# A change to a kernel

A Trainium2 kernel in Tile. Each change is traced through the code before it is run; then its result is given, and at the end why.

## The inputs

From the reference program:

~~~python
D_MODEL = 1024
BATCH = 1
SEQ = 256
DEPTH = 2
GRID_W = 64
NA_HEADS = 4
NA_HEAD_DIM = 64
NA_KH = 8
NA_KW = 16
NA_QB = 16
MLA_HEADS = 4
MLA_Q_LORA = 256
MLA_KV_LORA = 128
MLA_NOPE = 64
MLA_ROPE = 32
MLA_V = 64
GQA_HEADS = 8
GQA_KV_HEADS = 2
GQA_HEAD_DIM = 64
N_BRANCHES = 3
FFN_HIDDEN = -(-8 * D_MODEL // (3 * 256)) * 256
Q_BLOCK = 128
ROPE_THETA = 10000.0
AXIAL_THETA = 10000.0
NORM_EPS = 1e-6
N_MOD = 6
kernel_name = "hybrid_na_mla_gqa_encoder"
_drawn_inputs = setup_inputs
def setup_inputs(seed: int = 0) -> dict:
    key = jax.random.key(seed)
    ks = jax.random.split(key, 24)
    f32 = jnp.float32
    def w(k, shape, fan_in):
        return jax.random.normal(k, shape, f32) * fan_in ** -0.5
    def gain(k, shape):
        return 1.0 + 0.02 * jax.random.normal(k, shape, f32)
    L, D = DEPTH, D_MODEL
    return {
        "x": jax.random.normal(ks[0], (BATCH, SEQ, D), f32),
        "c": jax.random.normal(ks[1], (BATCH, D), f32),
        "ada_w": w(ks[2], (L, D, N_MOD * D), D),
        "ada_b": 0.02 * jax.random.normal(ks[3], (L, N_MOD * D), f32),
        "norm_mix_g": gain(ks[4], (L, D)),
        "norm_ffn_g": gain(ks[5], (L, D)),
        "w_in": w(ks[6], (L, D, _in_cols()), D),
        "na_rpb": 0.1 * jax.random.normal(ks[7], (L, NA_HEADS, 2 * NA_KH - 1, 2 * NA_KW - 1), f32),
        "mla_q_norm_g": gain(ks[8], (L, MLA_Q_LORA)),
        "mla_kv_norm_g": gain(ks[9], (L, MLA_KV_LORA)),
        "mla_w_uq": w(ks[10], (L, MLA_Q_LORA, MLA_HEADS * (MLA_NOPE + MLA_ROPE)), MLA_Q_LORA),
        "mla_w_ukv": w(ks[11], (L, MLA_KV_LORA, MLA_HEADS * (MLA_NOPE + MLA_V)), MLA_KV_LORA),
        "gqa_q_norm_g": gain(ks[12], (L, GQA_HEAD_DIM)),
        "gqa_k_norm_g": gain(ks[13], (L, GQA_HEAD_DIM)),
        "w_br_na": w(ks[14], (L, NA_HEADS * NA_HEAD_DIM, D), NA_HEADS * NA_HEAD_DIM),
        "w_br_mla": w(ks[15], (L, MLA_HEADS * MLA_V, D), MLA_HEADS * MLA_V),
        "w_br_gqa": w(ks[16], (L, GQA_HEADS * GQA_HEAD_DIM, D), GQA_HEADS * GQA_HEAD_DIM),
        "w_out": w(ks[17], (L, D, D), D),
        "ffn_w_gate_up": w(ks[18], (L, D, 2 * FFN_HIDDEN), D),
        "ffn_w_down": w(ks[19], (L, FFN_HIDDEN, D), FFN_HIDDEN),
        "final_norm_g": gain(ks[20], (D,)),
    }
def setup_inputs(seed=0):
    import zlib
    import numpy as np
    out = dict(_drawn_inputs(seed))
    spreads = {}
    factors = {'norm_mix_g': 6.47,
     'norm_ffn_g': 3.02,
     'na_rpb': 4.574,
     'mla_q_norm_g': 8.0,
     'mla_kv_norm_g': 8.0,
     'gqa_q_norm_g': 8.0,
     'gqa_k_norm_g': 8.0,
     'final_norm_g': 2.969}
    for name, (base, spread) in spreads.items():
        noise = np.random.default_rng([zlib.crc32(name.encode()), seed]).standard_normal(out[name].shape)
        drawn = base * np.exp(spread * noise) if base else spread * noise
        out[name] = __import__('jax').numpy.asarray(drawn.astype(out[name].dtype))
    for name, factor in factors.items():
        out[name] = (out[name] * factor).astype(out[name].dtype)
    return out
~~~

## The kernel

This version passes the check below.

~~~python
from contextlib import ExitStack
import numpy as np
import concourse.bass as bass
import concourse.tile as tile
from concourse import mybir
from concourse._compat import with_exitstack
F32 = mybir.dt.float32
F32R = mybir.dt.float32r
AF = mybir.ActivationFunctionType
ALU = mybir.AluOpType
AX = mybir.AxisListType
P = 128
L = 2
S = 256
D = 1024
NT = S // P
KC = D // P
W = 64
EPS = 1e-6
NEG = -3.0e38
FF = 2816
FFC = FF // P
LAG = 4
DC = 8
DEF = 8
DH = 10
DM = 4
DO = 2
DG = 4
DN = 3
@with_exitstack
def encoder_kernel(ctx: ExitStack, tc: tile.TileContext, x, consts, cols, rows, ada_b, rpb, ada_w, w_in,
                   w_uq, w_ukv, w_na, w_mla, w_gqa, w_out, w_gu, w_dn, fng, out):
    nc = tc.nc
    cpool = ctx.enter_context(tc.tile_pool(name="cpool", bufs=1))
    act = ctx.enter_context(tc.tile_pool(name="act", bufs=2))
    rawp = ctx.enter_context(tc.tile_pool(name="rawp", bufs=6))
    spl = ctx.enter_context(tc.tile_pool(name="spl", bufs=6))
    s4p = ctx.enter_context(tc.tile_pool(name="s4p", bufs=11))
    s2p = ctx.enter_context(tc.tile_pool(name="s2p", bufs=2))
    tmp = ctx.enter_context(tc.tile_pool(name="tmp", bufs=6))
    ppl = ctx.enter_context(tc.tile_pool(name="ppl", bufs=4))
    modp = ctx.enter_context(tc.tile_pool(name="modp", bufs=2))
    smp = ctx.enter_context(tc.tile_pool(name="smp", bufs=4))
    psmm = ctx.enter_context(tc.tile_pool(name="psmm", bufs=4, space=bass.MemoryType.PSUM))
    pstp = ctx.enter_context(tc.tile_pool(name="pstp", bufs=3, space=bass.MemoryType.PSUM))
    pso = ctx.enter_context(tc.tile_pool(name="pso", bufs=1, space=bass.MemoryType.PSUM))
    uid = [0]
    def nm(s):
        uid[0] += 1
        return f"{s}_{uid[0]}"
    def t4(shape, dtype=F32):
        return s4p.tile(shape, dtype, tag="s4", name=nm("s4"))
    def t2(shape, dtype=F32):
        return tmp.tile(shape, dtype, tag="tm", name=nm("tm"))
    def sm(n):
        return smp.tile([P, n], F32, tag=f"sm{n}", name=nm("sm"))
    def tpb():
        return pstp.tile([P, 512], F32, tag="tp", name=nm("tp"))
    x_sb = cpool.tile([P, NT, D], F32, name="x_sb")
    NCOL = cols.shape[1]
    cols_sb = cpool.tile([P, NCOL], F32, name="cols_sb")
    nc.sync.dma_start(cols_sb, cols)
    NCON = consts.shape[1]
    con = cpool.tile([P, NCON], F32, name="con")
    nc.sync.dma_start(con, consts)
    o = 0
    axC = con[:, o:o + 128].rearrange("p (t d) -> p t d", t=NT); o += 128
    axS = con[:, o:o + 128].rearrange("p (t d) -> p t d", t=NT); o += 128
    mlC = con[:, o:o + 64].rearrange("p (t d) -> p t d", t=NT); o += 64
    mlS = con[:, o:o + 64].rearrange("p (t d) -> p t d", t=NT); o += 64
    mask = con[:, o:o + 64]; o += 64
    ident = con[:, o:o + P]; o += P
    ones = cpool.tile([P, 1], F32, name="ones")
    nc.vector.memset(ones, 1.0)
    onesr = cpool.tile([P, P], F32R, name="onesr")
    nc.vector.tensor_copy(onesr, ones.to_broadcast([P, P]))
    nhalf = cpool.tile([P, 8], F32, name="nhalf")
    nc.vector.memset(nhalf, -0.5)
    sc = cpool.tile([P, KC], F32, name="sc")
    nc.scalar.activation(sc, cols_sb[:, 0:KC], AF.Silu)
    def colp(l, kind, j0, n):
        base = KC + l * 64 + {"b": 0, "gm": 48, "gf": 56}[kind]
        return cols_sb[:, base + j0: base + j0 + n]
    def rstd_of(ms, n):
        r = sm(n)
        nc.gpsimd.tensor_tensor(out=r, in0=ms, in1=nhalf[:, 0:n], op=ALU.pow)
        return r
    mods = {}
    def col_mod(l, m, j0, n, acc):
        if (l, m) not in mods:
            mods[(l, m)] = modp.tile([P, KC], F32, tag=f"c{m}", name=nm("cm"))
        dst = mods[(l, m)][:, j0:j0 + n]
        ps = tpb()
        pv = ps.rearrange("p (j q) -> p j q", j=4)
        for j in range(n):
            nc.tensor.transpose(pv[:, j, :], acc[:, j * P:(j + 1) * P], ident)
        red = sm(4)[:, 0:n]
        nc.vector.tensor_reduce(out=red, in_=pv[:, 0:n, :], op=ALU.add, axis=AX.X)
        bcol = colp(l, "b", m * KC + j0, n)
        if m in (1, 4):
            r2 = sm(4)[:, 0:n]
            nc.vector.tensor_tensor(out=r2, in0=red, in1=bcol, op=ALU.add)
            g = colp(l, "gm" if m == 1 else "gf", j0, n)
            nc.vector.scalar_tensor_tensor(out=dst, in0=r2, scalar=1.0, in1=g, op0=ALU.add, op1=ALU.mult)
        else:
            nc.vector.tensor_tensor(out=dst, in0=red, in1=bcol, op=ALU.add)
    def ada_acc(acc, raw, kc0, nk):
        for j in range(nk):
            kc = kc0 + j
            if kc == 0:
                nc.vector.tensor_scalar_mul(acc, raw[:, j, :], sc[:, 0:1])
            else:
                nc.vector.scalar_tensor_tensor(out=acc, in0=raw[:, j, :], scalar=sc[:, kc:kc + 1], in1=acc,
                                               op0=ALU.mult, op1=ALU.add)
    def ada_quarter_load(l, m, q):
        c0 = m * D + q * 256
        raws = []
        for u in range(2):
            raw = t4([P, 4, 256])
            nc.sync.dma_start(raw, ada_w[l, u * 512:(u + 1) * 512, c0:c0 + 256].rearrange("(k p) n -> p k n", p=P))
            raws.append(raw)
        return raws
    def ada_quarter(l, m, q, raws):
        if m == 1 or q >= 1:
            acc = modp.tile([P, 512], F32, tag="acc", name=nm("acc"))[:, 0:256]
            for u in range(2):
                ada_acc(acc, raws[u], 4 * u, 4)
            col_mod(l, m, q * 2, 2, acc)
        else:
            if (l, m) not in mods:
                mods[(l, m)] = modp.tile([P, KC], F32, tag=f"c{m}", name=nm("cm"))
            ps = tpb()
            for kc in range(KC):
                nc.tensor.matmul(ps[0:1, 0:256], sc[:, kc:kc + 1], raws[kc // 4][:, kc % 4, :], start=(kc == 0),
                                 stop=(kc == KC - 1))
            row = smp.tile([1, 256], F32, tag="row", name=nm("row"), bufs=1)
            nc.scalar.copy(row, ps[0:1, 0:256])
            pc = tpb()
            for j in range(2):
                nc.tensor.matmul(pc[:, j:j + 1], row[0:1, j * P:(j + 1) * P], ones[0:1, 0:1], start=True, stop=True)
            nc.vector.tensor_tensor(out=mods[(l, m)][:, q * 2:q * 2 + 2], in0=pc[:, 0:2],
                                    in1=colp(l, "b", m * KC + q * 2, 2), op=ALU.add)
    def ada_units(l, m, hf, row):
        st = {}
        def unit(u):
            def go():
                if u == 0:
                    st["acc"] = modp.tile([P, 512], F32, tag="acc", name=nm("acc"))
                raw = rawp.tile([P, 2, 512], F32, tag="raw", name=nm("raw"))
                c0 = m * D + hf * 512
                nc.sync.dma_start(raw, ada_w[l, u * 256:(u + 1) * 256, c0:c0 + 512].rearrange("(k p) n -> p k n", p=P))
                ada_acc(st["acc"], raw, 2 * u, 2)
                if u == 3:
                    fin()
            return go
        def fin():
            acc = st["acc"]
            if not row:
                later(DG, lambda: col_mod(l, m, hf * 4, 4, acc))
                return
            if hf == 0:
                mods[(l, m)] = modp.tile([P, D], F32, tag="G", name=nm("G"), bufs=1)
            bb = t2([P, 512])
            c0 = m * D + hf * 512
            nc.sync.dma_start(bb, ada_b[l, c0:c0 + 512].partition_broadcast(P))
            ah, al = t2([P, 512], F32R), t2([P, 512], F32R)
            split_to(ah, al, acc)
            def b_():
                ps = tpb()
                nc.tensor.matmul(ps, onesr, ah, start=True, stop=False)
                nc.tensor.matmul(ps, onesr, al, start=False, stop=True)
                nc.vector.tensor_tensor(out=mods[(l, m)][:, hf * 512:(hf + 1) * 512], in0=ps, in1=bb, op=ALU.add)
            later(DG, b_)
        return [unit(u) for u in range(4)]
    def act_tiles():
        return (act.tile([P, KC, S], F32R, tag="hi", name=nm("hi")),
                act.tile([P, KC, S], F32R, tag="lo", name=nm("lo")))
    def split_to(hi_ap, lo_ap, src):
        nc.scalar.copy(hi_ap, src)
        nc.vector.tensor_tensor(out=lo_ap, in0=src, in1=hi_ap.bitcast(F32), op=ALU.subtract)
    def sumsq(t, hf, ss):
        junk = t2([P, 512])
        nc.scalar.activation(junk, x_sb[:, t, hf * 512:(hf + 1) * 512], AF.Square, scale=1.0 / 32.0,
                             accum_out=ss[:, hf:hf + 1])
    def x_rstd(t, ss):
        ms = sm(1)
        nc.gpsimd.tensor_scalar(out=ms, in0=ss[:, 0:1], scalar1=ss[:, 1:2], scalar2=EPS, op0=ALU.add, op1=ALU.add)
        return rstd_of(ms, 1)
    def x_scaled(t, r, hf):
        xs = t2([P, 512])
        nc.vector.tensor_scalar_mul(xs, x_sb[:, t, hf * 512:(hf + 1) * 512], r)
        return xs
    def transposed(xs):
        ps = tpb()
        pv = ps.rearrange("p (j q) -> p j q", j=4)
        for j in range(4):
            nc.tensor.transpose(pv[:, j, :], xs[:, j * P:(j + 1) * P], ident)
        return pv
    def modulate(t, kc0, n, xT, A, B, hT):
        full = t2([P, 512])
        fv = full.rearrange("p (j q) -> p j q", j=4)
        for j in range(n + 1):
            if j < n:
                kc = kc0 + j
                nc.scalar.activation(fv[:, j, :], xT[:, j, :], AF.Identity, scale=A[:, kc:kc + 1], bias=B[:, kc:kc + 1])
            if j >= 1:
                kc = kc0 + j - 1
                split_to(hT[0][:, kc, t * P:(t + 1) * P], hT[1][:, kc, t * P:(t + 1) * P], fv[:, j - 1, :])
    def norm(t, ss, A, B, hT):
        r = x_rstd(t, ss)
        xs = [x_scaled(t, r, hf) for hf in range(2)]
        def b_():
            for hf in range(2):
                modulate(t, hf * 4, 4, transposed(xs[hf]), A, B, hT)
        later(DN, b_)
    items = []
    def add(srcs, nk, n, mm, post=None, pre=()):
        items.append(dict(srcs=srcs, nk=nk, n=n, mm=mm, post=post, pre=list(pre)))
        return items[-1]
    def load_split(it):
        nk, n = it["nk"], it["n"]
        raw = rawp.tile([P, 2, 512], F32, tag="raw", name=nm("raw"))
        c = 0
        for src in it["srcs"]:
            w = src.shape[1]
            nc.sync.dma_start(raw[:, 0:nk, c:c + w], src.rearrange("(k p) n -> p k n", p=P))
            c += w
        hi = spl.tile([P, 2, 512], F32R, tag="whi", name=nm("whi"))
        lo = spl.tile([P, 2, 512], F32R, tag="wlo", name=nm("wlo"))
        split_to(hi[:, 0:nk, 0:n], lo[:, 0:nk, 0:n], raw[:, 0:nk, 0:n])
        it["w"] = (hi, lo)
    def group(units_src, nkc, n, lhs, post, kc0=0, pres=None):
        ps = {}
        nu = (nkc + 1) // 2
        for u in range(nu):
            nk = min(2, nkc - 2 * u)
            def mm(t, it, u=u, nk=nk):
                if u == 0:
                    ps[t] = psmm.tile([P, 512], F32, tag="mm", name=nm("mm"))
                hi, lo = it["w"]
                for j in range(nk):
                    kc = 2 * u + j
                    first, last = kc == 0, kc == nkc - 1
                    nc.tensor.matmul(ps[t][:, 0:n], lhs(t, 0, kc), hi[:, j, 0:n], start=first, stop=False)
                    nc.tensor.matmul(ps[t][:, 0:n], lhs(t, 0, kc), lo[:, j, 0:n], start=False, stop=False)
                    nc.tensor.matmul(ps[t][:, 0:n], lhs(t, 1, kc), hi[:, j, 0:n], start=False, stop=last)
            pf = None
            if u == nu - 1:
                pf = lambda t: post(t, ps[t])
            add(units_src(u), nk, n, mm, pf)
    def lhs_of(T, off=0):
        return lambda t, part, kc: T[part][:, off + kc, t * P:(t + 1) * P]
    def kslice(w2d, c0, n):
        return lambda u: [w2d[u * 256:(u + 1) * 256, c0:c0 + n]]
    side = {}
    flush = set()
    cur = [0]
    deferred = []
    def later(k, fn):
        deferred.append((cur[0] + k, fn))
    def run_due(now):
        due = [f for d, f in deferred if d <= now]
        deferred[:] = [(d, f) for d, f in deferred if d > now]
        for f in due:
            f()
    def at(i, fn):
        side.setdefault(i, []).append(fn)
    ssn = {}
    def new_ss(key):
        ssn[key] = {t: smp.tile([P, 2], F32, tag="ss", name=nm("ss")) for t in range(NT)}
        return ssn[key]
    state = {}
    def layer(l):
        st = state.setdefault(l, {})
        if "hT" not in st:
            st["hT"] = None
        i0 = len(items)
        def params():
            rw = cpool.tile([P, 512], F32, tag="rw", name=nm("rw"))
            nc.sync.dma_start(rw, rows[l].partition_broadcast(P))
            st["rw"] = rw
            for nme, g0 in (("q", 384), ("k", 448)):
                gC = cpool.tile([P, NT, 64], F32, tag=f"gC{nme}", name=nm("gC"))
                gS = cpool.tile([P, NT, 64], F32, tag=f"gS{nme}", name=nm("gS"))
                g = rw[:, g0:g0 + 64]
                nc.gpsimd.tensor_tensor(out=gC, in0=axC, in1=g.unsqueeze(1).to_broadcast([P, NT, 64]), op=ALU.mult)
                gSv = gS.rearrange("p t (a b i) -> p t a b i", a=2, b=2)
                axv = axS.rearrange("p t (a b i) -> p t a b i", a=2, b=2)
                gv = g.rearrange("p (a b i) -> p a b i", a=2, b=2)
                for t in range(NT):
                    for b in range(2):
                        nc.gpsimd.tensor_tensor(out=gSv[:, t, :, b, :], in0=axv[:, t, :, b, :], in1=gv[:, :, 1 - b, :],
                                                op=ALU.mult)
                st["gC" + nme], st["gS" + nme] = gC, gS
            st["ml_s"] = smp.tile([P, NT, 2], F32, tag="mls", name=nm("mls"))
            st["kpe"] = cpool.tile([P, NT, 32], F32, tag="kpe", name=nm("kpe"))
            st["rq"] = cpool.tile([P, NT, 8], F32, tag="rq", name=nm("rq"))
        def na_bias():
            st["bias"] = []
            for t in range(NT):
                hk = t4([P, 16, W])
                for r in range(2):
                    base = rpb[l, 2 * t + r]
                    src = bass.AP(tensor=base.tensor, offset=base.offset, ap=[[1, W], [127, 16], [1, W]])
                    nc.sync.dma_start(hk[r * W:(r + 1) * W], src)
                b = t4([P, 16, W])
                rev = bass.AP(tensor=hk.tensor, offset=hk.offset + W - 1, ap=[list(hk.ap[0]), [W, 16], [-1, W]])
                for h in range(4):
                    nc.gpsimd.tensor_tensor(out=b[:, 4 * h:4 * h + 4, :], in0=rev[:, 4 * h:4 * h + 4, :],
                                            in1=mask.unsqueeze(1).to_broadcast([P, 4, W]), op=ALU.add)
                st["bias"].append(b)
        def lazy(key, shape):
            if key not in st:
                st[key] = t4(shape)
            return st[key]
        win = w_in[l]
        def post_g1(t, ps):
            c = t2([P, 416])
            nc.scalar.copy(c, ps[:, 0:416])
            junk = t2([P, 512])
            s = sm(2)
            nc.scalar.activation(junk[:, 0:256], c[:, 0:256], AF.Square, scale=1.0 / 16.0, accum_out=s[:, 0:1])
            nc.scalar.activation(junk[:, 256:384], c[:, 256:384], AF.Square, scale=float(128.0 ** -0.5),
                                 accum_out=s[:, 1:2])
            ms = sm(2)
            nc.vector.tensor_scalar_add(ms, s, EPS)
            r = rstd_of(ms, 2)
            rw = st["rw"]
            cn = t2([P, 384])
            nc.vector.scalar_tensor_tensor(out=cn[:, 0:256], in0=c[:, 0:256], scalar=r[:, 0:1], in1=rw[:, 0:256],
                                           op0=ALU.mult, op1=ALU.mult)
            nc.vector.scalar_tensor_tensor(out=cn[:, 256:384], in0=c[:, 256:384], scalar=r[:, 1:2], in1=rw[:, 256:384],
                                           op0=ALU.mult, op1=ALU.mult)
            def b_():
                tpt = tpb()
                tv = tpt.rearrange("p (j q) -> p j q", j=4)
                for j in range(3):
                    nc.tensor.transpose(tv[:, j, :], cn[:, j * P:(j + 1) * P], ident)
                cT = t4([P, 2, 3, P], F32R)
                st.setdefault("cT", {})[t] = cT
                split_to(cT[:, 0], cT[:, 1], tv[:, 0:3, :])
                kr = c[:, 384:416]
                kpe = st["kpe"][:, t, :]
                a = sm(32)
                nc.gpsimd.tensor_tensor(out=a, in0=kr, in1=mlC[:, t, :], op=ALU.mult)
                b = sm(32)
                for h in range(2):
                    nc.gpsimd.tensor_tensor(out=b[:, h * 16:(h + 1) * 16], in0=kr[:, (1 - h) * 16:(2 - h) * 16],
                                            in1=mlS[:, t, h * 16:(h + 1) * 16], op=ALU.mult)
                nc.gpsimd.tensor_tensor(out=kpe, in0=a, in1=b, op=ALU.add)
            later(DC, b_)
        def post_ga(t, ps):
            q = t2([P, 512])
            nc.scalar.copy(q, ps)
            def b_():
                tpt = tpb()
                tv = tpt.rearrange("p (j q) -> p j q", j=4)
                for j in range(4):
                    nc.tensor.transpose(tv[:, j, :], q[:, j * P:(j + 1) * P], ident)
                nc.scalar.copy(lazy("qkT", [P, 4, S])[:, :, t * P:(t + 1) * P], tv)
            later(DEF, b_)
        def rope64(dst, tmpv, xin, C, Sg, H):
            xv = xin.rearrange("p (h d) -> p h d", h=H)
            nc.vector.tensor_tensor(out=dst.rearrange("p (h d) -> p h d", h=H), in0=xv,
                                    in1=C.unsqueeze(1).to_broadcast([P, H, 64]), op=ALU.mult)
            x5 = xin.rearrange("p (h a b i) -> p h a b i", h=H, a=2, b=2)
            t5 = tmpv.rearrange("p (h a b i) -> p h a b i", h=H, a=2, b=2)
            s4 = Sg.rearrange("p (a b i) -> p a b i", a=2, b=2)
            for b in range(2):
                nc.vector.tensor_tensor(out=t5[:, :, :, b, :], in0=x5[:, :, :, 1 - b, :],
                                        in1=s4[:, :, b, :].unsqueeze(1).to_broadcast([P, H, 2, 16]), op=ALU.mult)
            nc.vector.tensor_tensor(out=dst, in0=dst, in1=tmpv, op=ALU.add)
        def post_gc(t, ps):
            g = lazy("gcv", [P, NT, 512])[:, t, :]
            nc.scalar.copy(g, ps)
            k = g[:, 256:384]
            junk = t2([P, 512])
            nc.scalar.activation(junk[:, 0:128], k, AF.Square, scale=0.125)
            ssk = sm(2)
            nc.vector.tensor_reduce(out=ssk, in_=junk[:, 0:128].rearrange("p (h d) -> p h d", h=2), op=ALU.add, axis=AX.X)
            ms = sm(2)
            nc.vector.tensor_scalar_add(ms, ssk, EPS)
            r = rstd_of(ms, 2)
            rt = t2([P, 512])
            rope64(rt[:, 0:128], rt[:, 128:256], k, st["gCk"][:, t, :], st["gSk"][:, t, :], 2)
            kd = rt[:, 256:512].rearrange("p (h u d) -> p h u d", h=2, u=2)
            for u in range(2):
                nc.vector.tensor_tensor(out=kd[:, :, u, :], in0=rt[:, 0:128].rearrange("p (h d) -> p h d", h=2),
                                        in1=r.unsqueeze(2).to_broadcast([P, 2, 64]), op=ALU.mult)
            def b_():
                tpt = tpb()
                tv = tpt.rearrange("p (j q) -> p j q", j=4)
                for j in range(2):
                    nc.tensor.transpose(tv[:, j, :], rt[:, 256 + j * P:256 + (j + 1) * P], ident)
                if t == 0:
                    st["kcT"] = s2p.tile([P, 2, S], F32, tag="s2", name=nm("kcT"))
                nc.scalar.copy(st["kcT"][:, :, t * P:(t + 1) * P], tv[:, 0:2, :])
            later(DEF, b_)
        def post_gd(t, ps):
            q = t2([P, 512])
            nc.scalar.copy(q, ps)
            a = t2([P, 512])
            nc.scalar.activation(a, q, AF.Square, scale=0.125)
            ssq = sm(8)
            nc.vector.tensor_reduce(out=ssq, in_=a.rearrange("p (h d) -> p h d", h=8), op=ALU.add, axis=AX.X)
            ms = sm(8)
            nc.vector.tensor_scalar_add(ms, ssq, EPS)
            r = rstd_of(ms, 8)
            nc.gpsimd.tensor_scalar_mul(st["rq"][:, t, :], r, 0.125)
            rt = t2([P, 512])
            rope64(rt, a, q, st["gCq"][:, t, :], st["gSq"][:, t, :], 8)
            def b_():
                tpt = tpb()
                tv = tpt.rearrange("p (j q) -> p j q", j=4)
                for j in range(4):
                    nc.tensor.transpose(tv[:, j, :], rt[:, j * P:(j + 1) * P], ident)
                nc.scalar.copy(lazy("qcT", [P, 4, S])[:, :, t * P:(t + 1) * P], tv)
            later(DEF, b_)
        def heads_T(src, dst, t):
            tpt = tpb()
            tv = tpt.rearrange("p (j q) -> p j q", j=4)
            for h in range(4):
                nc.tensor.transpose(tv[0:96, h, :], src[:, h * 96:(h + 1) * 96], ident)
            nc.scalar.copy(dst[0:96, :, t * P:(t + 1) * P], tv[0:96, :, :])
        def post_uq(t, ps):
            q = t2([P, 384])
            nc.scalar.copy(q, ps[:, 0:384])
            qv = q.rearrange("p (h d) -> p h d", h=4)
            pe = qv[:, :, 64:96]
            a = t2([P, 2, 4, 32])
            nc.vector.tensor_tensor(out=a[:, 0], in0=pe, in1=mlC[:, t, :].unsqueeze(1).to_broadcast([P, 4, 32]),
                                    op=ALU.mult)
            for b in range(2):
                nc.vector.tensor_tensor(out=a[:, 1, :, b * 16:(b + 1) * 16], in0=pe[:, :, (1 - b) * 16:(2 - b) * 16],
                                        in1=mlS[:, t, b * 16:(b + 1) * 16].unsqueeze(1).to_broadcast([P, 4, 16]),
                                        op=ALU.mult)
            nc.vector.tensor_tensor(out=pe, in0=a[:, 0], in1=a[:, 1], op=ALU.add)
            later(DEF, lambda: heads_T(q, lazy("qmT", [P, 4, S]), t))
        def post_ukv(t, ps):
            pv = ps.rearrange("p (h u d) -> p h u d", h=4, u=2)
            if t == 0:
                st["vb"] = s2p.tile([P, NT, 256], F32, tag="s2", name=nm("vb"))
            k = t2([P, 384])
            kv = k.rearrange("p (h d) -> p h d", h=4)
            nc.scalar.copy(st["vb"][:, t, :].rearrange("p (h d) -> p h d", h=4), pv[:, :, 1, :])
            nc.scalar.copy(kv[:, :, 0:64], pv[:, :, 0, :])
            nc.vector.tensor_copy(kv[:, :, 64:96], st["kpe"][:, t, :].unsqueeze(1).to_broadcast([P, 4, 32]))
            later(DEF, lambda: heads_T(k, lazy("kmT", [P, 4, S]), t))
        hlhs = lambda t, part, kc: st["hT"][part][:, kc, t * P:(t + 1) * P]
        clhs = lambda off: (lambda t, part, kc: st["cT"][t][:, part, off + kc, :])
        group(kslice(win, 768, 416), 8, 416, hlhs, post_g1)
        group(kslice(win, 0, 512), 8, 512, hlhs, post_ga)
        iGC = len(items)
        group(lambda u: [win[u * 256:(u + 1) * 256, 512:768], win[u * 256:(u + 1) * 256, 1696:1952]], 8, 512, hlhs,
              post_gc)
        if l == 0:
            a, b = items[i0:i0 + 4], items[i0 + 4:i0 + 8]
            items[i0:i0 + 8] = [v for ab in zip(a, b) for v in ab]
        group(lambda u: [w_uq[l]], 2, 384, clhs(0), post_uq)
        group(lambda u: [w_ukv[l]], 1, 512, clhs(2), post_ukv)
        iGD = len(items)
        group(kslice(win, 1184, 512), 8, 512, hlhs, post_gd)
        iG = len(items)
        st["gate"] = {}
        def post_gate(gi):
            def f(t, ps):
                if t == 0:
                    st["gate"][gi] = t4([P, NT, 512])
                nc.scalar.activation(st["gate"][gi][:, t, :], ps, AF.Tanh, scale=0.5)
            return f
        for gi in range(6):
            group(kslice(win, 1952 + gi * 512, 512), 8, 512, hlhs, post_gate(gi))
        iB = len(items)
        def attn_head(branch, h):
            d = {}
            hs = h % 4
            def s1():
                if branch == "na":
                    r0 = (h % 2) * 64
                    rows_ = slice(r0, r0 + 64)
                    q = lambda t: st["qkT"][rows_, h // 2, t * P:(t + 1) * P]
                    k = st["qkT"][rows_, 2 + h // 2, :]
                elif branch == "mla":
                    q = lambda t: st["qmT"][0:96, h, t * P:(t + 1) * P]
                    k = st["kmT"][0:96, h, :]
                else:
                    r0 = (h % 2) * 64
                    rows_ = slice(r0, r0 + 64)
                    q = lambda t: st["qcT"][rows_, h // 2, t * P:(t + 1) * P]
                    k = st["kcT"][rows_, h // 4, :]
                sp = tpb()
                sv = sp.rearrange("p (t k) -> p t k", t=NT)
                for t in range(NT):
                    nc.tensor.matmul(sv[:, t, :], q(t), k, start=True, stop=True)
                pt = ppl.tile([P, NT, S], F32, tag="pp", name=nm("P"))
                src = sv
                if branch == "na":
                    for t in range(NT):
                        nc.vector.scalar_tensor_tensor(
                            out=pt[:, t, :], in0=sv[:, t, :], scalar=0.125,
                            in1=st["bias"][t].rearrange("p (h r) c -> p h (r c)", h=4)[:, h, :],
                            op0=ALU.mult, op1=ALU.add)
                    src = pt
                mx = sm(2)
                nc.vector.tensor_reduce(out=mx, in_=src, op=ALU.max, axis=AX.X, negate=True)
                scale = [1.0, 1.0]
                nb = mx
                if branch == "mla":
                    scale = [float(96.0 ** -0.5)] * 2
                    nb = sm(2)
                    nc.vector.tensor_scalar_mul(nb, mx, scale[0])
                elif branch == "gqa":
                    scale = [st["rq"][:, t, h:h + 1] for t in range(NT)]
                    nb = sm(2)
                    nc.vector.tensor_tensor(out=nb, in0=mx, in1=st["rq"][:, :, h], op=ALU.mult)
                if hs == 0:
                    st["rs"] = smp.tile([P, NT, 4], F32, tag="rs", name=nm("rs"))
                d["rs"] = st["rs"]
                for t in range(NT):
                    nc.scalar.activation(pt[:, t, :], src[:, t, :], AF.Exp, bias=nb[:, t:t + 1], scale=scale[t],
                                         accum_out=d["rs"][:, t, hs:hs + 1])
                d["pt"] = pt
            def s2():
                tp_ = tpb()
                tv = tp_.rearrange("p (k q) -> p k q", k=NT)
                for k in range(NT):
                    for t in range(NT):
                        nc.tensor.transpose(tv[:, k, t * P:(t + 1) * P], d["pt"][:, t, k * P:(k + 1) * P], ident)
                ptT = ppl.tile([P, NT, S], F32, tag="pp", name=nm("PT"))
                if h % 2 == 0:
                    nc.vector.tensor_copy(ptT, tv)
                else:
                    nc.scalar.copy(ptT, tv)
                d["ptT"] = ptT
            def s3():
                ptT = d["ptT"]
                if hs == 0:
                    st["o"] = pso.tile([P, 512], F32, tag="o", name=nm("o"))
                ov = st["o"].rearrange("p (t h d) -> p t h d", t=NT, h=4)
                for t in range(NT):
                    for k in range(NT):
                        if branch == "na":
                            v = st["gcv"][:, k, h * 64:(h + 1) * 64]
                        elif branch == "mla":
                            v = st["vb"][:, k, h * 64:(h + 1) * 64]
                        else:
                            v = st["gcv"][:, k, 384 + (h // 4) * 64:384 + (h // 4 + 1) * 64]
                        nc.tensor.matmul(ov[:, t, hs, :], ptT[:, k, t * P:(t + 1) * P], v, start=(k == 0),
                                         stop=(k == NT - 1))
                if hs == 3:
                    rc = smp.tile([P, NT, 4], F32, tag="rc", name=nm("rc"))
                    nc.vector.reciprocal(rc, d["rs"])
                    on = t2([P, 512])
                    nv = on.rearrange("p (t h d) -> p t h d", t=NT, h=4)
                    nc.vector.tensor_tensor(out=nv, in0=ov, in1=rc.unsqueeze(3).to_broadcast([P, NT, 4, 64]), op=ALU.mult)
                    if st.get("oT") is None:
                        st["oT"] = act_tiles()
                    def b_():
                        tp2 = tpb()
                        t2v = tp2.rearrange("p (j q) -> p j q", j=2)
                        for j in range(2):
                            for t in range(NT):
                                nc.tensor.transpose(t2v[:, j, t * P:(t + 1) * P],
                                                    on[:, t * 256 + j * P:t * 256 + (j + 1) * P], ident)
                        c0 = {"na": 0, "mla": 2, "gqa": 4 + 2 * (h // 4)}[branch]
                        split_to(st["oT"][0][:, c0:c0 + 2, :], st["oT"][1][:, c0:c0 + 2, :], t2v)
                    later(DO, b_)
            return s1, s2, s3
        tasks = [attn_head("na", h) for h in range(4)] + [attn_head("mla", h) for h in range(4)] \
            + [attn_head("gqa", h) for h in range(8)]
        s = iG
        span = (iB - 2) - s
        seq = []
        for i in range(len(tasks) + 2):
            for stage in range(3):
                if 0 <= i - stage < len(tasks):
                    seq.append(tasks[i - stage][stage])
        for i, f in enumerate(seq):
            at(s + (i * span) // len(seq), f)
        flush.add(i0)
        at(i0, params)
        at(i0 + 8, na_bias)
        st["m"] = {}
        def post_br(bi, cg):
            def f(t, ps):
                g = st["gate"][bi * 2 + cg][:, t, :]
                if bi == 0:
                    m = t2([P, 512])
                    st["m"][t] = m
                    nc.vector.scalar_tensor_tensor(out=m, in0=g, scalar=1.0, in1=ps, op0=ALU.add, op1=ALU.mult)
                    return
                m = st["m"][t]
                y = t2([P, 512])
                nc.vector.scalar_tensor_tensor(out=y, in0=g, scalar=1.0, in1=ps, op0=ALU.add, op1=ALU.mult)
                nc.gpsimd.tensor_tensor(out=m, in0=m, in1=y, op=ALU.add)
                if bi == 2:
                    if st.get("mT") is None:
                        st["mT"] = act_tiles()
                    def b_():
                        tpt = tpb()
                        tv = tpt.rearrange("p (j q) -> p j q", j=4)
                        for j in range(4):
                            nc.tensor.transpose(tv[:, j, :], m[:, j * P:(j + 1) * P], ident)
                        hi = st["mT"][0][:, cg * 4:cg * 4 + 4, t * P:(t + 1) * P]
                        lo = st["mT"][1][:, cg * 4:cg * 4 + 4, t * P:(t + 1) * P]
                        nc.scalar.mul(hi, tv, 0.5)
                        nc.vector.scalar_tensor_tensor(out=lo, in0=tv, scalar=0.5, in1=hi.bitcast(F32), op0=ALU.mult,
                                                       op1=ALU.subtract)
                    later(DM, b_)
            return f
        olhs = lambda off: (lambda t, part, kc: st["oT"][part][:, off + kc, t * P:(t + 1) * P])
        for cg in range(2):
            for bi, (wt, nk, off) in enumerate(((w_na[l], 2, 0), (w_mla[l], 2, 2), (w_gqa[l], 4, 4))):
                group(kslice(wt, cg * 512, 512), nk, 512, olhs(off), post_br(bi, cg))
        iO = len(items)
        flush.add(iO)
        def post_res(key, m, after):
            def f_(cg):
                def f(t, ps):
                    G = mods[(l, m)][:, cg * 512:(cg + 1) * 512]
                    xa = x_sb[:, t, cg * 512:(cg + 1) * 512]
                    y = t2([P, 512])
                    nc.vector.tensor_tensor(out=y, in0=ps, in1=G, op=ALU.mult)
                    nc.vector.tensor_tensor(out=xa, in0=xa, in1=y, op=ALU.add)
                    if key not in ssn:
                        new_ss(key)
                    sumsq(t, cg, ssn[key][t])
                    if cg == 1:
                        after(t)
                return f
            return f_
        def after_mix(t):
            if t == 0:
                st["h2T"] = act_tiles()
            norm(t, ssn[(l, "f")][t], mods[(l, 4)], mods[(l, 3)], st["h2T"])
        mlhs = lambda t, part, kc: st["mT"][part][:, kc, t * P:(t + 1) * P]
        pr = post_res((l, "f"), 2, after_mix)
        for cg in range(2):
            group(kslice(w_out[l], cg * 512, 512), 8, 512, mlhs, pr(cg))
        iF = len(items)
        flush.add(iF)
        st["hid"] = {}
        st["sg"] = {}
        flhs = lambda t, part, kc: st["h2T"][part][:, kc, t * P:(t + 1) * P]
        def hid_out(gi, n, t, sgv, up):
            hd = t2([P, 512])
            nc.vector.tensor_tensor(out=hd[:, 0:n], in0=sgv, in1=up, op=ALU.mult)
            nj = n // P
            def b_():
                tpt = tpb()
                tv = tpt.rearrange("p (j q) -> p j q", j=4)
                for j in range(nj):
                    nc.tensor.transpose(tv[:, j, :], hd[:, j * P:(j + 1) * P], ident)
                ht = t4([P, 2, 4, P], F32R)
                st["hid"][(gi, t)] = ht
                split_to(ht[:, 0, 0:nj], ht[:, 1, 0:nj], tv[:, 0:nj])
            later(DH, b_)
        def post_gt(gi):
            def f(t, ps):
                sg = t2([P, 512])
                nc.scalar.activation(sg, ps, AF.Silu)
                st["sg"][(gi, t)] = sg
            return f
        def post_up(gi):
            return lambda t, ps: hid_out(gi, 512, t, st["sg"][(gi, t)], ps)
        def post_last(t, ps):
            sg = t2([P, 512])
            nc.scalar.activation(sg[:, 0:256], ps[:, 0:256], AF.Silu)
            hid_out(5, 256, t, sg[:, 0:256], ps[:, 256:512])
        wg = w_gu[l]
        for gi in range(5):
            group(kslice(wg, gi * 512, 512), 8, 512, flhs, post_gt(gi))
            group(kslice(wg, FF + gi * 512, 512), 8, 512, flhs, post_up(gi))
        group(lambda u: [wg[u * 256:(u + 1) * 256, 2560:2816], wg[u * 256:(u + 1) * 256, FF + 2560:FF + 2816]], 8, 512,
              flhs, post_last)
        iD = len(items)
        def after_ffn(t):
            if l + 1 < L:
                s_ = state.setdefault(l + 1, {"hT": None})
                if t == 0:
                    s_["hT"] = act_tiles()
                norm(t, ssn[(l, "n")][t], mods[(l + 1, 1)], mods[(l + 1, 0)], s_["hT"])
            else:
                r = x_rstd(t, ssn[(l, "n")][t])
                for hf in range(2):
                    y = t2([P, 512])
                    nc.vector.scalar_tensor_tensor(out=y, in0=x_sb[:, t, hf * 512:(hf + 1) * 512], scalar=r,
                                                   in1=state["fng"][:, hf * 512:(hf + 1) * 512], op0=ALU.mult,
                                                   op1=ALU.mult)
                    nc.sync.dma_start(out[t * P:(t + 1) * P, hf * 512:(hf + 1) * 512], y)
        dlhs = lambda t, part, kc: st["hid"][(kc // 4, t)][:, part, kc % 4, :]
        pr2 = post_res((l, "n"), 5, after_ffn)
        for cg in range(2):
            group(kslice(w_dn[l], cg * 512, 512), FFC, 512, dlhs, pr2(cg))
        iE = len(items)
        def spread(units, a, b):
            n = len(units)
            for i, f in enumerate(units):
                at(a + (i * (b - a)) // n, f)
        spread([f for m, row in ((2, True), (4, False), (3, False)) for hf in range(2) for f in ada_units(l, m, hf, row)],
               i0 + 24, iB + 4)
        un = [f for hf in range(2) for f in ada_units(l, 5, hf, True)]
        if l + 1 < L:
            un += [f for m in (1, 0) for hf in range(2) for f in ada_units(l + 1, m, hf, False)]
        else:
            def load_fng():
                f = t4([P, D])
                nc.sync.dma_start(f, fng.partition_broadcast(P))
                state["fng"] = f
            at(iF + 30, load_fng)
        spread(un, iF + 10, iD)
    state[0] = {"hT": None}
    ss0 = new_ss((0, "m"))
    for l in range(L):
        layer(l)
    xT0 = {}
    rawq = {}
    def first_a():
        rawq[(1, 0)] = ada_quarter_load(0, 1, 0)
        for t in range(NT):
            nc.sync.dma_start(x_sb[:, t, :], x[t * P:(t + 1) * P, :])
        rawq[(0, 0)] = ada_quarter_load(0, 0, 0)
        for t in range(NT):
            for hf in range(2):
                sumsq(t, hf, ss0[t])
            r = x_rstd(t, ss0[t])
            for hf in range(2):
                xT0[(t, hf)] = ppl.tile([P, 4, P], F32, tag="pp", name=nm("xT"))
                nc.scalar.copy(xT0[(t, hf)], transposed(x_scaled(t, r, hf)))
        state[0]["hT"] = act_tiles()
    def first_q(q):
        for m in (1, 0):
            ada_quarter(0, m, q, rawq[(m, q)] if q == 0 else ada_quarter_load(0, m, q))
        for t in range(NT):
            modulate(t, 2 * q, 2, xT0[(t, q // 2)][:, (q % 2) * 2:(q % 2) * 2 + 2, :], mods[(0, 1)], mods[(0, 0)], state[0]["hT"])
    def run_mm(t, i):
        it = items[i]
        it["mm"](t, it)
        if it["post"]:
            it["post"](t)
    def step(t, i):
        run_due(cur[0])
        run_mm(t, i)
        cur[0] += 1
    pend = []
    for i, it in enumerate(items):
        if i in flush:
            while pend:
                step(1, pend.pop(0))
        if i == 0:
            first_a()
            first_q(0)
        if i < 6 and i % 2 == 0:
            first_q(i // 2 + 1)
        for f in side.get(i, ()):
            f()
        load_split(it)
        if len(pend) >= LAG:
            step(1, pend.pop(0))
        step(0, i)
        pend.append(i)
        if i < 8:
            step(1, pend.pop(0))
    while pend:
        step(1, pend.pop(0))
    run_due(10 ** 9)
def _tables():
    f = np.float32
    t = np.arange(S)
    pos_t, pos_r, pos_c = t.astype(f), (t // W).astype(f), (t % W).astype(f)
    def cs(pos):
        half = 16
        inv = f(1.0) / (f(10000.0) ** (np.arange(half, dtype=f) / f(half)))
        ang = (pos[:, None] * inv[None, :]).astype(f)
        c, s = np.cos(ang).astype(f), np.sin(ang).astype(f)
        return np.concatenate([c, c], 1), np.concatenate([-s, s], 1)
    rC, rS = cs(pos_r)
    cC, cS = cs(pos_c)
    mC, mS = cs(pos_t)
    axC, axS = np.concatenate([rC, cC], 1), np.concatenate([rS, cS], 1)
    def tok(a):
        return a.reshape(NT, P, -1).transpose(1, 0, 2).reshape(P, -1)
    q = np.arange(P) % W
    ws = np.clip(q - 8, 0, W - 16)
    kc = np.arange(W)
    valid = (kc[None, :] >= ws[:, None]) & (kc[None, :] < ws[:, None] + 16)
    mask = np.where(valid, 0.0, NEG).astype(f)
    return np.ascontiguousarray(np.concatenate([tok(axC), tok(axS), tok(mC), tok(mS), mask, np.eye(P, dtype=f)], 1),
                                dtype=f)
def _layout(inputs):
    a = {k: np.ascontiguousarray(v) for k, v in inputs.items()}
    def col(v):
        return v.reshape(-1, P).T
    cols = np.concatenate([col(a["c"].reshape(D))] + [
        np.concatenate([col(a["ada_b"][l]), col(a["norm_mix_g"][l]), col(a["norm_ffn_g"][l])], 1) for l in range(L)], 1)
    rows = np.concatenate([a["mla_q_norm_g"], a["mla_kv_norm_g"], a["gqa_q_norm_g"], a["gqa_k_norm_g"]], 1)
    rp = np.zeros((L, 4, 15, 127), np.float32)
    rp[..., 48:79] = a["na_rpb"]
    rp = rp[..., ::-1]
    rp = np.stack([rp[:, :, 7 - r:11 - r] for r in range(4)], 1).reshape(L, 4, 16, 127)
    return [
        ("x", a["x"].reshape(S, D)), ("consts", _tables()), ("cols", cols), ("rows", rows), ("ada_b", a["ada_b"]),
        ("rpb", rp), ("ada_w", a["ada_w"]), ("w_in", a["w_in"]), ("w_uq", a["mla_w_uq"]), ("w_ukv", a["mla_w_ukv"]),
        ("w_na", a["w_br_na"]), ("w_mla", a["w_br_mla"]), ("w_gqa", a["w_br_gqa"]), ("w_out", a["w_out"]),
        ("w_gu", a["ffn_w_gate_up"]), ("w_dn", a["ffn_w_down"]), ("fng", a["final_norm_g"]),
    ]
def kernel(**inputs):
    import concourse.bacc as _bacc
    from concourse.bass_utils import run_bass_kernel_spmd as _run
    nc = _bacc.Bacc("TRN2", target_bir_lowering=False, num_devices=1)
    arrays, args = {}, []
    for name, arr in _layout(inputs):
        arr = np.ascontiguousarray(arr)
        arrays[f"in_{name}_dram"] = arr
        args.append(nc.dram_tensor(f"in_{name}_dram", arr.shape, mybir.dt.from_np(arr.dtype), kind="ExternalInput").ap())
    args.append(nc.dram_tensor("out_0_dram", (S, D), F32, kind="ExternalOutput").ap())
    with tile.TileContext(nc) as tc:
        encoder_kernel(tc, *args)
    r = _run(nc, [arrays], core_ids=[0])
    return r.results[0]["out_0_dram"].reshape(1, S, D)
~~~

## The check

Each version is built for the chip and then run in the instruction-level simulator with its race detector on. The run must end, and the outputs must be finite and agree with the reference within bounds. A version can fail by a data race, a semaphore race, a deadlock, NaN or inf, wrong values, a read of memory that it has not written, or a refusal by the build. The simulator fills memory that was never written with NaN and refuses most reads of bytes that still belong to an earlier tile. Tile gives a tile its slot at its first write; tiles of one tag take their slots in the order in which the code first writes them, while other ready work may be reordered; a deadlock over slots is found when the kernel is built. The race detector takes semaphore waits and drains, with what follows from them, as order. Queue order serves between TensorE's matmuls and transposes, except in the row-tile case below; on another engine it does not order a compute instruction's write after an earlier compute instruction's read, whatever the distance. It also counts as data races, when nothing orders them, two engines on one PSUM bank and 32-partition quadrant, reads included; two matmuls from different row tiles of one tiling mode into one bank and quadrant; and two Pool instructions in which different Q7 cores both read or both write the same 16 partitions, the cores being counted from each operand's start partition. A wait on an engine's compute instruction covers its earlier compute instructions. Most reads of SBUF or PSUM bytes last written under another tensor's name are refused, padding included.

## Change 1, to the kernel above

~~~diff
--- before.py
+++ after.py
@@ -20,7 +20,7 @@
 NEG = -3.0e38
 FF = 2816
 FFC = FF // P
-LAG = 4
+LAG = 5
 DC = 8
 DEF = 8
 DH = 10
~~~

### Trace

1. The diff has one hunk: `LAG = 4` becomes `LAG = 5`. `LAG` is read only in `if len(pend) >= LAG: step(1, pend.pop(0))`. It therefore moves when token tile t=1 is emitted for the items that this line pops. That touches the lifetimes of `whi`/`wlo` (6 slots) and `mm` (4 banks), and the value of `cur[0]` at which `later(...)` callbacks fall due. No shape, engine or operand changes.

2. Weight slots. At item i, `load_split(it)` runs while `pend` holds i-5..i-1, so six items are live in `spl`, `bufs=6`. Item i takes the slot of i-6, whose last reader `step(1, i-6)` was emitted in iteration i-1. For i=20 that is item 14, popped at 19. Six fit exactly, and the release precedes the new write in the code.

3. PSUM. A four-unit group g holds its t=0 bank over iterations 4g..4g+3 and its t=1 bank over 4g+5..4g+8. That is about two live banks out of four, and one-unit groups close within a step. Nothing is exhausted.

4. Layer 0 items: g1 and ga interleaved 0–7, gc 8–11, uq 12, ukv 13, gd 14–17, so iG=18. Six gates of four units follow, so iB=42. Items 0–7 pop at once (`if i < 8`), giving item k the step numbers 2k and 2k+1. Items 8–11 take only t=0, at cur 16, 17, 18, 19.

5. Is `cT` ready for uq? g1 posts on item 6 at cur 12 and 13, so with `DC = 8` the callbacks are due at 20 and 21. At item 12 `pend` has length 4, below 5, so there is no pop and `step(0, 12)` runs at cur 20. `run_due(cur[0])` executes first with `d <= now`, and cT[0] is made just in time. Item 13 pops 8 at 21, which makes cT[1], then runs t=0 at 22. This closes with zero margin.

6. From item 13 on, iteration i pops i-5 at cur 21+2(i-13) and runs t=0 at the next value. Iteration 17 uses 29 and 30; 18 uses 31 and 32; 21 uses 37 and 38; 22 begins at 39.

7. Attention tasks. `span = (iB - 2) - s` = 22, and `seq` has 48 entries. Positions 0, 1–2, 3–5 and 6–8 belong to loop trips 0–3, so position 9 is `s1` of task 4, which is MLA head 0. It is placed at 18 + (9*22)//48 = 22. `for f in side.get(i, ())` runs before any step of item 22, so the last `run_due` was at cur 38.

8. What does that `s1` read? It reads `q` from `qmT` for both t, and `k = st["kmT"][0:96, h, :]`, all 256 columns. qmT: t=0 posts at cur 20, due 28; t=1 is item 12 popped in iteration 17 at 29, due 37. Both halves are written.

9. kmT: t=0 posts at cur 22, due 30, which creates the tile through `lazy`. t=1 is item 13, popped in iteration 18 at cur 31; `later(DEF, ...)` with 8 gives 39. 39 exceeds 38, so `heads_T(k, ..., 1)` is emitted only in the first step of iteration 22, after `s1`. Columns 128–255 of kmT head 0 are unwritten when the matmul that reads them is emitted. With LAG 4, item 13 pops in iteration 17 at cur 30, due 38, while item 22 starts at 40; there the write came first.

10. Can Tile order it correctly? Its dependencies follow the traced order, so the later copy becomes a write after this read and cannot precede it. The `s4` slot was cycled by the 16 ada quarter tiles and the bias tiles, so those columns hold bytes of an earlier tile.

11. Remaining places. NA `s1` at item 18 needs qkT, due 22 and 23, already run. gcv t=1 posts in iteration 16. The flushes before iO, iF and layer 1 emit five t=1 steps, covering the DM and DN of t=0; t=1 is first used six steps after its own post. No key is missing at trace time. The twelve `hid` tiles in eleven `s4` slots wait for `step(0, iD+12)`, whose weights wait for `step(1, iD+6)`; neither depends on hid(5,1), so no cycle appears.

12. Finding: the one fault is certain on every schedule. MLA head 0 in layer 0 reads the t=1 half of kmT before it is written. The build should go through, and the simulator should refuse that read as stale or unwritten memory, ahead of any NaN or wrong value.

Verdict before the run: it reads memory that it has not written, or goes out of bounds (chance of passing: 3 in 100).

### Result

The version read memory that it had not written, or went out of bounds.

~~~text
RuntimeError: Attempt to read data for sbuf tensor s4_201_850 (id: 183) accessed memory that's potentially conflicting with
  - s4_96_445 (line 53, id: 91)
~~~

## Trying a fix

Step 9 found it: `s4_201_850` (id 183), likely `kmT`, is read over columns whose slot last held `s4_96_445` (id 91). Layer 1 repeats it: due 287, last `run_due` 286. The t=1 copy must be emitted one step earlier, so only `post_ukv`'s delay needs shortening.

~~~diff
--- before.py
+++ after.py
@@ -447,5 +447,5 @@
             nc.scalar.copy(kv[:, :, 0:64], pv[:, :, 0, :])
             nc.vector.tensor_copy(kv[:, :, 64:96], st["kpe"][:, t, :].unsqueeze(1).to_broadcast([P, 4, 32]))
-            later(DEF, lambda: heads_T(k, lazy("kmT", [P, 4, S]), t))
+            later(DEF - 1, lambda: heads_T(k, lazy("kmT", [P, 4, S]), t))
         hlhs = lambda t, part, kc: st["hT"][part][:, kc, t * P:(t + 1) * P]
         clhs = lambda off: (lambda t, part, kc: st["cT"][t][:, part, off + kc, :])
~~~

The t=1 half of `kmT` falls due at 38 in layer 0 and 286 in layer 1, each the last `run_due` before MLA head 0, with no margin. `qcT` is due at 47 against 48, and 295 against 296. The order in which `s4` tiles are first written stays the same, and no tile is added. The earlier transposes shift slot release slightly; a fault hidden further on is the remaining risk, judged small. Chance of passing: 90 in 100.

The patched version passed the check.

The pass confirms that the order held in both layers and that the deeper lag builds. The patch, not run on a chip, cures the fault and keeps `LAG = 5`; it gives up one step of the `kmT` delay, for t=0 as well. "must be emitted one step earlier" is too strong: placing `s1` of MLA head 0 one item later, at item 23 in layer 0, would also put the write first, untested. Setting `s = iG + 1` alone does not do that: `span` then shrinks to 21, and 19 + (9*21)//48 is still 22.

## Why change 1 failed

The rule is the check's refusal of bytes that belong to an earlier tile; the emission order comes from the code. Before the change, `LAG = 4` put the t=1 post at cur 30, due 38, while item 22 started at 40.

A chip would be harmed too: by the code, the score matmul multiplies leftover `ada_w` values as keys. Not run there.

The trace in hindsight. Step 9 decided it: due 39 against a last `run_due` at 38. The pass of the patched version, which shortens only the `kmT` delay by one step, bears it out.

Step 3 is false in "about two live banks out of four". While items 0–7 interleave g1 and ga, t=0 and t=1 of both groups are open, so four of the four `mm` banks are live. Its close still stands, since `if i < 8` pops at once and `LAG` does not reach those items.

The pass bears out step 11 on the `hid` slots and on missing keys, although its count omits the `s4` tile of `load_fng`, which makes `hid` (5, 0) wait for a slot too in layer 1. Step 10 is loose on the bias tiles: by the message the slot's last holder was s4_96, an ada quarter tile. Counting the `nm` calls in the order of the code gives `s4_201` to `kmT`. The lifetimes after item 22 under `LAG = 5`, which the first run did not reach, passed in the patched version.

Step 12 is too narrow in "the one fault": layer 1 repeats the order. With C the value of `cur[0]` at its `i0`, ukv's t=1 posts at C+31 and, with `DEF`, is due at C+39, while the side tasks of item i0+22 are emitted after the `run_due` at C+38.

To carry over. When a pipeline lag changes in a generator with step-counted deferrals and item-indexed side tasks, recompute for each deferred write, second token tile and later layers included, whether its due step comes before the first item whose side task reads it.
